# Two-layer modulated mixer and FFN network with residual layer norms

A Trainium2 kernel in raw Bass for eight cores, and a series of changes to it. Each change is traced through the code, then its result is given.

Each core takes eight tiles of 512 tokens through the four phases of `PHASES`, a gated mixer and a squared-ReLU FFN in each of two layers, with activations held transposed in SBUF and tile results passed between phases through `xs_d` in DRAM. Weight halves stream through a ring of six `WR` buffers, either cast on load from `wsl_d` or read from a bf16 copy in `wb_d` that earlier tiles have written. TensorE multiplies them with `hT`, `yT` or `h1T` into six rotating PSUM banks, while banks 6 and 7 collect layer-norm sums. `resid_evac` adds the residual into `pre`, `h_make` prepares the next item's `hT`, and the closing layer norm is queued in `later` and run in small steps inside the next item. Every `k.op` and `k.dma` names byte-range `Region` objects that record the last writer and the readers as semaphore counts, and waits are taken from those.

## The inputs

The reference program's inputs, by name, type and shape, before any split over the cores:

~~~text
x: float32 [16, 2048, 2048]
c: float32 [16, 2048]
w_mod: float32 [2, 2048, 12288]
b_mod: float32 [2, 12288]
w_in: float32 [2, 2048, 3584]
w_pool: float32 [2, 4, 128, 128]
ls_pool: float32 [2, 512]
conv_w: float32 [2, 31, 768]
conv_b: float32 [2, 768]
ln_conv_g: float32 [2, 768]
ln_conv_b: float32 [2, 768]
w_sgu: float32 [2, 6, 128, 128]
b_sgu: float32 [2, 6, 128]
ln_sgu_g: float32 [2, 768]
ln_sgu_b: float32 [2, 768]
w_out: float32 [2, 2048, 2048]
ln_mix_g: float32 [2, 2048]
ln_mix_b: float32 [2, 2048]
w_ff1: float32 [2, 2048, 8192]
w_ff2: float32 [2, 8192, 2048]
ln_ff_g: float32 [2, 2048]
ln_ff_b: float32 [2, 2048]
~~~

## The kernel

This version passes the check below. Parts that the changes do not touch are left out, as marked.

~~~python
import numpy as np
import concourse.bass as bass
import concourse.mybir as mybir
from concourse.bass_utils import run_bass_kernel_spmd
from contextlib import ExitStack
F32 = mybir.dt.float32
BF16 = mybir.dt.bfloat16
U8 = mybir.dt.uint8
I32 = mybir.dt.int32
F32R = mybir.dt.float32r
AF = mybir.ActivationFunctionType
ALU = mybir.AluOpType
D = 2048
KC = 16
T = 512
L_ALL = 2
SEQ = 2048
NSLOT = 44
SLOTE = 8192
ALPHA = (2.0 * L_ALL) ** 0.25
EPS = 1e-5
EPSM = EPS / (ALPHA * ALPHA)
NCORES = 8
NGC = 192
NTILE = 8
NR = 6
PHASES = [("M", 0), ("F", 0), ("M", 1), ("F", 1)]
class Sem:
    def __init__(self, h):
        self.h = h
        self.count = 0
class Region:
    _all = {}
    def __init__(self, space, lo, hi, name=""):
        self.space, self.lo, self.hi, self.name = space, lo, hi, name
        self.w = None
        self.r = {}
        self._ov = None
        self._ver = -1
        Region._all.setdefault(space, []).append(self)
    def overlaps(self):
        lst = Region._all[self.space]
        if self._ver != len(lst):
            self._ov = [o for o in lst if o.lo < self.hi and self.lo < o.hi]
            self._ver = len(lst)
        return self._ov
class Eng:
    def __init__(self, h, sem, is_pe=False):
        self.h, self.sem, self.is_pe = h, sem, is_pe
        self.known = {}
class K:
    def __init__(self, nc, es):
        self.nc, self.es = nc, es
        self.eng = {}
        for name, h in (("pe", nc.tensor), ("act", nc.scalar), ("dve", nc.vector),
                        ("pool", nc.gpsimd), ("sp", nc.sync)):
            self.eng[name] = Eng(h, self.newsem("e_" + name), is_pe=(name == "pe"))
    def newsem(self, name):
        return Sem(self.es.enter_context(self.nc.semaphore(name)))
    def _waits(self, E, reads, writes):
        deps = {}
        def add(tk):
            s, v = tk
            if deps.get(s, 0) < v:
                deps[s] = v
# ... lines 66 to 82 left out
    def op(self, eng, fn, reads=(), writes=(), inc=True):
        E = self.eng[eng]
        self._waits(E, reads, writes)
        ins = fn()
        v = E.sem.count + 1
        if inc:
            ins.then_inc(E.sem.h, 1)
            E.sem.count += 1
        for R in reads:
            if R.r.get(E.sem, 0) < v:
                R.r[E.sem] = v
        for R in writes:
            R.w = (E.sem, v)
            R.r = {}
        return ins
    def dma(self, q, out, in_, reads, writes, sem, **kw):
        E = self.eng[q]
        self._waits(E, reads, writes)
        ins = E.h.dma_start(out=out, in_=in_, **kw)
        ins.then_inc(sem.h, 16)
        sem.count += 16
        for R in reads:
            R.r[sem] = sem.count
        for R in writes:
            R.w = (sem, sem.count)
            R.r = {}
        return ins
    def dmas(self, q, pairs, reads, writes, sem):
        E = self.eng[q]
        self._waits(E, reads, writes)
        for out, in_ in pairs:
            E.h.dma_start(out=out, in_=in_).then_inc(sem.h, 16)
            sem.count += 16
        for R in reads:
            R.r[sem] = sem.count
        for R in writes:
            R.w = (sem, sem.count)
            R.r = {}
class Buf:
    def __init__(self, arena_ap, lo, nbytes, name):
        self.a, self.lo, self.nbytes, self.name = arena_ap, lo, nbytes, name
        self.reg = Region("sb", lo, lo + nbytes, name)
        self._subs = {}
    def v(self, dt, lo=0, n=None):
        esz = 4 if dt in (F32, I32, F32R) else (2 if dt == BF16 else 1)
        if n is None:
            n = (self.nbytes - lo) // esz
        return self.a[:, self.lo + lo:self.lo + lo + n * esz].bitcast(dt)
    def sub(self, lo, nbytes):
        key = (lo, nbytes)
        if key not in self._subs:
            self._subs[key] = Region("sb", self.lo + lo, self.lo + lo + nbytes, f"{self.name}[{lo}]")
        return self._subs[key]
NMS = 12
SLOT_COLS = [8192, 8192, 8192, 6144, 6144, 8192, 8192, 4096] + [8192] * 36
MOD_AFTER = {"M": [0, 2, 5, 6], "F": [15, 18, 21, 24]}
def _mod_plan():
    plan = {("M", 0, 0): [8, 9, 10, 11]}
    for t in range(6):
        plan[("M", 0, 1 + t)] = [12 + 2 * t, 13 + 2 * t]
    for t in range(6):
        plan[("F", 0, 2 + t)] = [24 + 4 * t + i for i in range(4)]
    return plan
def _cast_plan():
    plan, keep = {}, {}
    f0 = [NMS + s for s in range(32)]
    pre = f0[3::8]
    for i, g in enumerate(pre):
        plan[("M", 0, 2 + i)] = [g]
    for i, g in enumerate(g for g in f0 if g not in pre):
        keep[g] = (0, 1, 1, 2, 2, 3, 3)[i % 7]
    l1 = [NSLOT + s for s in range(NSLOT)]
    for ph, l, ti, n in [("F", 0, 3, 2)] + [("F", 0, t, 6) for t in range(4, 8)] + [("M", 1, t, 2) for t in range(8)]:
        plan[(ph, l, ti)], l1 = l1[:n], l1[n:]
    for g in list(range(NMS)) + l1:
        keep[g] = 0
    return plan, keep
def build_program():
    nc = bass.Bass("TRN2", target_bir_lowering=False)
    ntok = NTILE * T
    def dram(name, shape, dt, kind):
        return nc.dram_tensor(name, shape, dt, kind=kind).ap()
    x_d = dram("x", [ntok, D], F32, "ExternalInput")
    y_d = dram("y", [ntok, D], F32, "ExternalOutput")
    wsl_d = dram("wsl", [L_ALL * NSLOT * 128, SLOTE], F32, "ExternalInput")
    wmod_d = dram("wmod", [NGC // 4 * 128, 8192], F32, "ExternalInput")
    bmod_d = dram("bmod", [128, NGC], F32, "ExternalInput")
    c2_d = dram("c2", [128, 32], F32, "ExternalInput")
    NPP = L_ALL * (24 * 8 + 6 * 3 + 4 + 16 * 4 + 12)
# ... lines 172 to 174 left out
    wst_d = dram("wst", [128, L_ALL * 6 * 128], F32, "ExternalInput")
    wb_d = dram("wb", [L_ALL * NSLOT * 128, SLOTE], BF16, "Internal")
    HW = 32 + SEQ
    hb_d = dram("hb", [L_ALL * 2 * 6 * 128, HW], BF16, "Internal")
    xs_d = [None] + [dram(f"xs{i}", [NTILE * 128, KC * T], F32, "Internal") for i in range(1, 4)]
    Region._all = {}
    es = ExitStack()
    with es:
        k = K(nc, es)
        ARENA = 212800
        arena_t = es.enter_context(nc.sbuf_tensor("arena", [128, ARENA], U8))
        arena = arena_t[:, :]
        psum_t = es.enter_context(nc.psum_tensor("ps", [128, 8 * 512], F32))
        psum = psum_t[:, :]
        banks = [psum[:, i * 512:(i + 1) * 512] for i in range(8)]
        bank_r = [Region("ps", i * 2048, (i + 1) * 2048, f"bank{i}") for i in range(8)]
        rr = [0]
        def nextbank():
            i = rr[0] % 6
            rr[0] += 1
            return banks[i], bank_r[i]
        SUMB, SQB = 6, 7
        cur = [0]
        def alloc(name, nbytes):
            lo = (cur[0] + 63) // 64 * 64
            cur[0] = lo + nbytes
            assert cur[0] <= ARENA, (name, cur[0])
            return Buf(arena, lo, nbytes, name)
        HT = alloc("hT", 16384)
        PRE = alloc("pre", 32768)
        U0 = (cur[0] + 63) // 64 * 64
        cur[0] = U0 + 65536
        WR = [alloc(f"wr{i}", 8192) for i in range(NR)]
        uo = [U0]
        def ualloc(name, nbytes):
            lo = (uo[0] + 63) // 64 * 64
            uo[0] = lo + nbytes
            assert uo[0] <= U0 + 65536, (name, uo[0] - U0)
            return Buf(arena, lo, nbytes, name)
        YT = ualloc("yT", 16384)
        AT = ualloc("aT", 2 * 528 * 4)
        PT = ualloc("ptmp", 2 * 528 * 4)
        NR4 = 6
        R4 = Buf(arena, PRE.lo, NR4 * 4352, "r4")
        HC = Buf(arena, PT.lo, 3 * 1024, "hcT")
        VLN = Buf(arena, AT.lo, 4 * 768 * 2, "vln")
        assert PT.lo + PT.nbytes - AT.lo >= 4 * 768 * 2
        VG = Buf(arena, PRE.lo + 6 * 2048, 4 * 768 * 4, "vg")
        XT = [ualloc(f"xt{i}", 2048) for i in range(7)]
        XB = ualloc("xb", 4 * 2048)
        CW = ualloc("cw", 24 * 8 * 32 * 2)
        WMT = ualloc("wmt", 6 * 128 * 2)
        WPB = ualloc("wpb", 4 * 128 * 2)
        B2 = ualloc("b2", 6 * 128 * 4)
        WST32 = Buf(arena, XB.lo, 3072, "wst32")
        BSR = Buf(arena, XB.lo + 3072, 3072, "bsr")
        WP32 = Buf(arena, XB.lo + 6144, 2048, "wp32")
        H1 = Buf(arena, U0, 65536, "h1T")
        WMB = [Buf(arena, PRE.lo, 16384, "wmb0"), Buf(arena, PRE.lo + 16384, 16384, "wmb1"), HT]
        XN = WR[0:4]
        XI = alloc("xi", 4 * 2048)
        XR = alloc("xr", 4 * 2048)
        XO = alloc("xo", 2 * 2048)
        ACC = alloc("acc", 2 * 2048)
        ONE32 = alloc("one32", 512)
        TMPA = alloc("tmpa", 2048)
        FT = alloc("ft", 2 * 2048)
        XT += [alloc(f"xt{i}", 2048) for i in range(7, 10)]
        SQT = FT
        ID32 = alloc("id32", 512)
        I4 = alloc("i4", 128)
        ONEB = alloc("oneb", 256)
        PP = alloc("pp", NPP * 4)
        MOD2 = alloc("mod2", NGC * 2 * 4)
        DER = alloc("der", 4 * L_ALL * 32 * 4)
        INVC = alloc("invc", 4 * 16 * 4)
        AHALO = alloc("ahalo", 4 * 16 * 4)
        SMALL = alloc("small", 512)
        EPSB = alloc("eps", 16)
        BMD = alloc("bmd", NGC * 4)
        CSTAT = alloc("cstat", KC * 32 * 2)
        C2 = Buf(arena, FT.lo, 128, "c2")
        ONESF = ONE32
        IOTA = Buf(arena, FT.lo + 1024, 64, "iota")
        IOTF = Buf(arena, FT.lo + 1088, 64, "iotf")
# ... lines 260 to 268 left out
        def ppv(nm, l, i0=0, n=1):
            o, per = ppo[nm]
            a = o + l * per + i0
            return PP.v(F32)[:, a:a + n]
# ... lines 273 to 325 left out
        cw = CW.v(BF16).rearrange("p (g m) -> p g m", m=32)
        def prr(kc):
            return PRE.sub(kc * 2048, 2048)
        def hr(kc):
            return HT.sub(kc * 1024, 1024)
        def yr(kc):
            return YT.sub(kc * 1024, 1024)
        def h1r(j):
            return H1.sub(j * 1024, 1024)
        def hcr(c):
            return HC.sub(c % 3 * 1024, 1024)
        def atr(s):
            return AT.sub(s * 2112, 2112)
        def xir(s):
            return XI.sub(s * 2048, 2048)
        def xrr(s):
            return XR.sub(s * 2048, 2048)
        def xor_(s):
            return XO.sub(s * 2048, 2048)
        def vgr(s):
            return VG.sub(s * 3072, 3072)
        def smr(s):
            return SMALL.sub(s * 128, 128)
        def ftr(s):
            return FT.sub(s * 2048, 2048)
        for buf, src in ((C2, c2_d), (BMD, bmod_d), (PP, pp_d)):
# ... lines 352 to 356 left out
        def mod_all(l, m):
            gc = l * 96 + m * 16
            return mod2[:, gc * 2:(gc + 16) * 2].rearrange("p (k b) -> p k b", b=2)
        def modr(l, m):
            return MOD2.sub((l * 96 + m * 16) * 8, 128)
        def dr(idx, l):
            return DER.sub((idx * L_ALL + l) * 128, 128)
        def dv(idx, l):
            a = (idx * L_ALL + l) * 32
            return der[:, a:a + 32].rearrange("p (k b) -> p k b", b=2)
        def dsc(idx, l, kc, b):
            a = (idx * L_ALL + l) * 32 + kc * 2 + b
            return der[:, a:a + 1]
        def shv(l, m, kc, b):
            a = (l * 96 + m * 16 + kc) * 2 + b
            return mod2[:, a:a + 1]
# ... lines 373 to 385 left out
        def mod_fold():
# ... lines 387 to 390 left out
            for c4 in range(4):
                k.op("pe", lambda c4=c4, bank=bank: nc.tensor.matmul(
                    bank[:, c4 * 2:c4 * 2 + 2], lhsT=modt[:, c4 * 128:(c4 + 1) * 128], rhs=selb,
                    start=True, stop=True), [MODT, I4.reg], [bankr], inc=(c4 == 3))
            gc = grp * 4
            k.op("dve", lambda bank=bank, gc=gc: nc.vector.tensor_tensor(
                out=mod2[:, gc * 2:gc * 2 + 8].rearrange("p (c b) -> p c b", b=2),
                in0=bank[:, 0:8].rearrange("p (c b) -> p c b", b=2),
                in1=BMD.v(F32)[:, gc:gc + 4].unsqueeze(2).to_broadcast([128, 4, 2]), op=ALU.add),
                [bankr, BMD.reg], [MOD2.sub(gc * 8, 32)])
            l, m, q = grp // 24, (grp % 24) // 4, grp % 4
            if q == 3 and m in (1, 4):
                idx = S1M if m == 1 else S1F
                k.op("dve", lambda: nc.vector.tensor_scalar(out=dv(idx, l), in0=mod_all(l, m), scalar1=1.0,
                                                           scalar2=None, op0=ALU.add), [modr(l, m)], [dr(idx, l)])
            if q == 3 and m in (2, 5):
                idx = GMA if m == 2 else GFA
                k.op("dve", lambda: nc.vector.tensor_scalar(out=dv(idx, l), in0=mod_all(l, m), scalar1=1.0 / ALPHA,
                                                           scalar2=None, op0=ALU.mult), [modr(l, m)], [dr(idx, l)])
        stream = []
        for it in items:
            ph, l, ti = it
            mods = dict(zip(MOD_AFTER[ph], mod_plan.get(it, [])))
            for s in (0, 1, 2, 5, 3, 4, 6, 7, 8, 9, 10, 11) if ph == "M" else range(12, 44):
                stream += [("w", l, s, h, ti) for h in range(1 if s == 7 else 2)]
                if s in mods:
                    stream += [("mod", mods[s], h) for h in range(2)]
        st = {"issued": 0, "taken": 0}
        def half(s, h):
            n = 4096 if s == 7 else SLOT_COLS[s] // 2
            return slice(h * n, (h + 1) * n), n
        def w_issue():
            i = st["issued"]
            key = stream[i]
            rb_ = WR[i % NR]
            if key[0] == "mod":
                _, g, h = key
                k.dma("pool", rb_.v(BF16), wmod_d[g * 128:(g + 1) * 128, h * 4096:(h + 1) * 4096], [], [rb_.reg],
                      ringsem_sw[i % NR], max_dma_last_dim=8192)
            else:
                _, l, s, h, ti = key
                g = l * NSLOT + s
                cols, n = half(s, h)
                rows = slice(g * 128, (g + 1) * 128)
                if ti <= keep_at.get(g, -1):
                    k.dma("pool", rb_.v(BF16)[:, 0:n], wsl_d[rows, cols], [], [rb_.reg], ringsem_sw[i % NR],
                          max_dma_last_dim=8192)
                else:
                    assert R_slot[g, h].w is not None
                    k.dma("sp", rb_.v(BF16)[:, 0:n], wb_d[rows, cols], [R_slot[g, h]], [rb_.reg], ringsem[i % NR])
            st["issued"] += 1
        def w_get(*key, hold=0):
            i = st["taken"]
            assert stream[i][:len(key)] == key, (stream[i], key)
            while st["issued"] <= min(i + NR - 1 - hold, len(stream) - 1):
                w_issue()
            st["taken"] += 1
            if key[0] == "w":
                _, l, s, h, ti = stream[i]
                g = l * NSLOT + s
                if keep_at.get(g, -1) == ti:
                    cols, n = half(s, h)
                    k.dma("sp", wb_d[g * 128:(g + 1) * 128, cols], WR[i % NR].v(BF16)[:, 0:n], [WR[i % NR].reg],
                          [R_slot[g, h]], stsem[i % NR])
            return WR[i % NR]
        def mod_here(it, s):
            mods = dict(zip(MOD_AFTER[it[0]], mod_plan.get(it, [])))
            if s in mods:
                mod_fold()
                a = w_get("mod", mods[s], 0)
                mod_group(mods[s], a, w_get("mod", mods[s], 1, hold=1))
        casts = {"n": 0, "queue": [], "credit": 0.0, "rate": 0.0}
        def cast_tile(it, ticks):
            while casts["queue"]:
                cast_one()
            casts["queue"] = list(cast_plan.get(it, []))
            casts["credit"], casts["rate"] = 0.0, len(casts["queue"]) / (0.9 * ticks)
        def cast_one():
            g = casts["queue"].pop(0)
            s = castsem[casts["n"] % 8]
            casts["n"] += 1
            n = SLOT_COLS[g % NSLOT]
            rows = slice(g * 128, (g + 1) * 128)
            E = k.eng["pool"]
            if E.known.get(s, 0) < s.count:
                E.h.wait_ge(s.h, s.count)
                E.known[s] = s.count
            k.dma("pool", wb_d[rows, 0:n], wsl_d[rows, 0:n], [], [R_slot[g, 0], R_slot[g, 1]], s, max_dma_last_dim=8192)
        later = []
        def step(n=1):
            for _ in range(n):
                if later:
                    later.pop(0)()
        def tick(n=1):
            casts["credit"] += casts["rate"] * n
            while casts["queue"] and casts["credit"] >= 1.0:
                casts["credit"] -= 1.0
                cast_one()
        def ln_stats(nfeat, eps_col):
            inv = 1.0 / nfeat
            k.op("act", lambda: nc.scalar.activation(out=tmpa, in_=banks[SUMB], func=AF.Square, scale=inv),
                 [bank_r[SUMB]], [TMPA.reg])
            k.op("dve", lambda: nc.vector.scalar_tensor_tensor(out=tmpa, in0=banks[SQB], scalar=inv, in1=tmpa,
                                                              op0=ALU.mult, op1=ALU.subtract),
                 [bank_r[SQB], TMPA.reg], [TMPA.reg])
            k.op("act", lambda: nc.scalar.activation(out=tmpa, in_=tmpa, func=AF.Sqrt,
                                                    bias=epsb[:, eps_col:eps_col + 1], scale=1.0),
                 [TMPA.reg, EPSB.reg], [TMPA.reg])
            k.op("dve", lambda: nc.vector.reciprocal(out=banks[SQB], in_=tmpa), [TMPA.reg], [bank_r[SQB]])
        xocnt = [0]
        def main_ln(it):
            ph, l, ti = it
            gname, bname = ("lnmg", "lnmb") if ph == "M" else ("lnfg", "lnfb")
            pi = PHASES.index((ph, l))
            lastp = pi == len(PHASES) - 1
            def norm(kc):
                k.op("dve", lambda: nc.vector.scalar_tensor_tensor(
                    out=pre[:, kc, :], in0=banks[SUMB], scalar=-1.0 / D, in1=pre[:, kc, :],
                    op0=ALU.mult, op1=ALU.add), [prr(kc), bank_r[SUMB]], [prr(kc)])
                k.op("dve", lambda: nc.vector.tensor_tensor(out=pre[:, kc, :], in0=banks[SQB], in1=pre[:, kc, :],
                                                           op=ALU.mult), [prr(kc), bank_r[SQB]], [prr(kc)])
                k.op("act", lambda: nc.scalar.activation(
                    out=pre[:, kc, :], in_=pre[:, kc, :], func=AF.Identity,
                    scale=ppv(gname, l, kc), bias=ppv(bname, l, kc)), [prr(kc), PP.reg], [prr(kc)])
            def store(q):
                k.dma("act", xs_d[pi + 1][ti * 128:(ti + 1) * 128, q * 2048:(q + 1) * 2048],
                      PRE.v(F32)[:, q * 2048:(q + 1) * 2048], [prr(q * 4 + j) for j in range(4)],
                      [R_xs[pi + 1, ti, q * 4 + j] for j in range(4)], presem[q])
            def put(kc):
                bank, bankr = nextbank()
                for tb in range(4):
                    k.op("pe", lambda tb=tb: nc.tensor.transpose(
                        bank[:, tb * 128:(tb + 1) * 128], pre[:, kc, tb * 128:(tb + 1) * 128], id32),
                        [prr(kc), ID32.reg], [bankr], inc=(tb == 3))
                s = xocnt[0] % 2
                xocnt[0] += 1
                k.op("act", lambda: nc.scalar.activation(out=xo[:, s, :], in_=bank, func=AF.Copy), [bankr], [xor_(s)])
                k.dma("sp", y_d[ti * T:(ti + 1) * T, kc * 128:(kc + 1) * 128].rearrange("(b p) f -> p b f", p=128),
                      xo[:, s, :].rearrange("p (b f) -> p b f", f=128), [xor_(s)], [R_y[ti, kc]], xosem[s])
            def one(kc):
                norm(kc)
                if lastp and kc >= 2:
                    put(kc - 2)
                if not lastp and kc % 4 == 1 and kc > 1:
                    store(kc // 4 - 1)
            out = [lambda: ln_stats(float(D), 1)]
            out += [lambda kc=kc: one(kc) for kc in range(KC)]
            if lastp:
                out += [lambda: put(KC - 2), lambda: put(KC - 1)]
            else:
                out += [lambda: store(3)]
            return out
        def resid_evac(it, gidx, oc, bank, bankr):
            ph, l, ti = it
            b = ti * T // SEQ
            s = oc % 4
            res, resr = (XT[oc].v(F32), XT[oc].reg) if it[:2] == PHASES[0] else (xr_[:, s, :], xrr(s))
            k.op("dve", lambda: nc.vector.scalar_tensor_tensor(
                out=pre[:, oc, :], in0=bank, scalar=dsc(gidx, l, oc, b), in1=res,
                op0=ALU.mult, op1=ALU.add), [bankr, resr, dr(gidx, l)], [prr(oc)])
            sqd, sqr = (acc[:, 1, :], accr[1]) if oc == 0 else (ft[:, oc % 2, :], ftr(oc % 2))
            k.op("act", lambda: nc.scalar.activation(out=sqd, in_=pre[:, oc, :], func=AF.Square), [prr(oc)], [sqr])
            if oc == 1:
                k.op("pool", lambda: nc.gpsimd.tensor_tensor(out=acc[:, 0, :], in0=pre[:, 0, :], in1=pre[:, 1, :],
                                                            op=ALU.add), [prr(0), prr(1)], [accr[0]])
            if oc > 1:
                k.op("pool", lambda: nc.gpsimd.tensor_tensor(out=acc[:, 0, :], in0=acc[:, 0, :], in1=pre[:, oc, :],
                                                            op=ALU.add), [accr[0], prr(oc)], [accr[0]])
            if oc > 0:
                k.op("pool", lambda: nc.gpsimd.tensor_tensor(out=acc[:, 1, :], in0=acc[:, 1, :], in1=sqd,
                                                            op=ALU.add), [accr[1], sqr], [accr[1]])
        def stats():
            for i, bn in enumerate((SUMB, SQB)):
                k.op("pe", lambda i=i, bn=bn: nc.tensor.matmul(
                    banks[bn], lhsT=ONE32.v(F32), rhs=acc[:, i, :], start=True, stop=True),
                    [ONE32.reg, accr[i]], [bank_r[bn]])
        def resid_load(it, oc):
            ph, l, ti = it
            pi = PHASES.index((ph, l))
            if pi == 0:
                return
            s = oc % 4
            k.dma("sp", xr_[:, s, :], xs_d[pi][ti * 128:(ti + 1) * 128, oc * T:(oc + 1) * T],
                  [R_xs[pi, ti, oc]], [xrr(s)], xrsem[s])
        def h_load(it, kc):
            ph, l, ti = it
            pi = PHASES.index((ph, l))
            s = kc % 4
            if pi == 0:
                if s == 0:
                    q = kc // 4
                    buf = (XI, XB)[q % 2]
                    k.dma("sp", buf.v(F32).rearrange("p (b f) -> p b f", f=512),
                          x_d[ti * T:(ti + 1) * T, q * 512:(q + 1) * 512].rearrange("(b p) f -> p b f", p=128),
                          [], [buf.reg], xisem[q % 2])
            else:
                k.dma("sp", xi[:, s, :], xs_d[pi][ti * 128:(ti + 1) * 128, kc * T:(kc + 1) * T],
                      [R_xs[pi, ti, kc]], [xir(s)], xisem[s])
        def h_first(it):
            ahead = 8 if it[:2] == PHASES[0] else 4
            for kc in range(ahead):
                h_load(it, kc)
        def h_next(it, kc):
            if it[:2] != PHASES[0]:
                ahead = kc + 4
            else:
                ahead = kc + 5 if kc % 4 == 3 else KC
            if ahead < KC:
                h_load(it, ahead)
        def turn(kc):
            buf = (XI, XB)[kc // 4 % 2]
            bank, bankr = nextbank()
            for tb in range(4):
                c0 = tb * 512 + kc % 4 * 128
                k.op("pe", lambda tb=tb, c0=c0: nc.tensor.transpose(
                    bank[:, tb * 128:(tb + 1) * 128], buf.v(F32)[:, c0:c0 + 128], id32),
                    [buf.reg, ID32.reg], [bankr], inc=(tb == 3))
            return bank, bankr
        def h_make(it, kc):
            ph, l, ti = it
            pi = PHASES.index((ph, l))
            b = ti * T // SEQ
            s = kc % 4
            sidx, shm = (S1M, 0) if ph == "M" else (S1F, 3)
            if pi == 0:
                bank, bankr = turn(kc)
                src, srcr = XT[kc].v(F32), XT[kc].reg
                k.op("dve", lambda: nc.vector.tensor_copy(out=src, in_=bank), [bankr], [srcr])
            else:
                src, srcr = xi[:, s, :], xir(s)
            k.op("act", lambda: nc.scalar.activation(
                out=hT[:, kc, :], in_=src, func=AF.Identity, scale=dsc(sidx, l, kc, b), bias=shv(l, shm, kc, b)),
                [srcr, dr(sidx, l), modr(l, shm)], [hr(kc)])
        k.op("pool", lambda: nc.gpsimd.memset(ONESF.v(F32), 1.0), [], [ONESF.reg])
        k.op("pool", lambda: nc.gpsimd.affine_select(
            out=ID32.v(F32), in_=ONESF.v(F32), pattern=[[1, 128]], compare_op=ALU.is_equal,
            fill=0.0, base=0, channel_multiplier=-1), [ONESF.reg], [ID32.reg])
        for i in range(3):
            k.dma("pool", WMB[i].v(BF16), wmod_d[i * 128:(i + 1) * 128, :], [], [WMB[i].reg], wmsem[i],
                  max_dma_last_dim=8192)
        for tb in range(4):
# ... lines 632 to 661 left out
            def sums():
                for h0, n in ((0, 4), (4, 2)):
                    bank, bankr = nextbank()
                    k.op("pe", lambda: nc.tensor.matmul(
                        bank[:, 0:n * 128], lhsT=oneb, rhs=WMT.v(BF16)[:, h0 * 128:(h0 + n) * 128], start=True,
                        stop=True), [ONEB.reg, WMT.reg], [bankr])
                    for h in range(h0, h0 + n):
                        k.op("dve", lambda h=h: nc.vector.scalar_tensor_tensor(
                            out=b2[:, h, :], in0=bank[:, (h - h0) * 128:(h - h0 + 1) * 128], scalar=ppv("sgb", l, h),
                            in1=bsr[:, h, :], op0=ALU.mult, op1=ALU.add), [bankr, BSR.reg, PP.reg], [B2.reg])
            return sums
        sums0 = mixer_consts(0)
        def start_mod(grp):
            mod_group(grp, WMB[grp % 3])
            mod_fold()
            if grp + 3 < 8:
                g = grp + 3
                k.dma("pool", WMB[g % 3].v(BF16), wmod_d[g * 128:(g + 1) * 128, :], [], [WMB[g % 3].reg],
                      wmsem[g % 3], max_dma_last_dim=8192)
# ... lines 681 to 693 left out
        for kc in range(KC):
# ... lines 695 to 698 left out
            else:
                k.op("dve", lambda kc=kc: nc.vector.tensor_scalar(
                    out=hT[:, kc, :], in0=XT[kc].v(F32), scalar1=dsc(S1M, 0, kc, 0), scalar2=shv(0, 0, kc, 0),
                    op0=ALU.mult, op1=ALU.add), [XT[kc].reg, dr(S1M, 0), modr(0, 0)], [hr(kc)])
        def mm16(bank, bankr, wbuf, c, src, srcr, order=None):
            wv = wbuf.v(BF16)
            order = order or range(KC)
            for ki, kc in enumerate(order):
                e0 = (c % 2 * 16 + kc) * 128
                k.op("pe", lambda ki=ki, kc=kc, e0=e0: nc.tensor.matmul(
                    bank, lhsT=wv[:, e0:e0 + 128], rhs=src[:, kc, :], start=(ki == 0), stop=(ki == KC - 1)),
                    [wbuf.reg, srcr(kc)], [bankr], inc=(ki == KC - 1))
        def mm32(bank, bankr, wbuf, h, src, srcr):
            wv = wbuf.v(BF16)
            for j in range(32):
                kc = h * 32 + j
                k.op("pe", lambda j=j, kc=kc: nc.tensor.matmul(
                    bank, lhsT=wv[:, j * 128:(j + 1) * 128], rhs=src[:, kc, :], start=(kc == 0), stop=(kc == 63)),
                    [wbuf.reg, srcr(kc)], [bankr], inc=(j == 31))
        def mixer(it, nxt):
# ... lines 719 to 722 left out
            sums = (sums0 if l == 0 else mixer_consts(l)) if ti == 0 else None
            def keep(c):
                r0, t0 = ((l * 2 + b) * 6 + c) * 128, 32 + (ti * T) % SEQ
                k.dma("sp", hb_d[r0:r0 + 128, t0:t0 + T], hcT[:, c % 3, :], [hcr(c)], [R_hb[l, ti, c]], hbsem[c % 3])
            def spread(c):
                n = c
                assert len(later) <= (11, 7, 7, 3, 3, 0)[c]
                r0, t0 = ((l * 2 + b) * 6 + c) * 128, 32 + (ti * T) % SEQ
                rows = hb_d[r0:r0 + 128, :].rearrange("(g p) t -> p g t", p=32)
                reg = R4.sub(n * 4352, 4352)
                if seq_start:
                    k.op("pool", lambda: nc.gpsimd.memset(r4[:, n, :, 4:36], 0.0), [], [reg])
                    k.dmas("sp", [(r4[32 * sh:32 * sh + 32, n, :, 32 + sh:544], rows[:, :, t0:t0 + T - sh])
                                  for sh in range(4)], [R_hb[l, ti, c]], [reg], r4sem[n])
                else:
                    k.dmas("sp", [(r4[32 * sh:32 * sh + 32, n, :, 4:544], rows[:, :, t0 - 28 - sh:t0 + T - sh])
                                  for sh in range(4)], [R_hb[l, ti - 1, c], R_hb[l, ti, c]], [reg], r4sem[n])
            SPREAD_AT = {5: 0, 7: 1, 8: 2, 9: 3, 11: 4}
            for ci in range(12):
                if ci % 2 == 0:
                    wbuf = w_get("w", l, ci // 4, ci // 2 % 2)
                c = ci // 2
                bank, bankr = nextbank()
                mm16(bank, bankr, wbuf, ci, hT, hr)
                fr = ftr(c % 2)
                if ci % 2 == 0:
                    k.op("act", lambda: nc.scalar.activation(out=ft[:, c % 2, :], in_=bank, func=AF.Sigmoid),
                         [bankr], [fr])
                else:
                    k.op("dve", lambda: nc.vector.tensor_tensor(
                        out=hcT[:, c % 3, :], in0=bank, in1=ft[:, c % 2, :], op=ALU.mult), [bankr, fr], [hcr(c)])
                if ci > 0:
                    step(2)
                tick()
                if ci % 2 == 1:
                    keep(c)
                if ci in SPREAD_AT:
                    spread(SPREAD_AT[ci])
                if ci % 4 == 1:
                    mod_fold()
                if ci == 5 and sums:
                    sums()
                if ci % 4 == 3:
                    mod_here(it, ci // 4)
            while later:
                step()
            def pool_scan(g):
                s = g % 2
# ... lines 771 to 774 left out
                while c < w:
                    dst, dstr = ptmp[:, i % 2, :], PT.sub((i % 2) * 2112, 2112)
                    k.op("dve", lambda src=src, dst=dst, c=c: nc.vector.tensor_tensor(
                        out=dst[:, 2 * c - 1:528], in0=src[:, 2 * c - 1:528], in1=src[:, c - 1:528 - c],
                        op=ALU.add), [srcr], [dstr])
                    src, srcr = dst, dstr
                    c *= 2
# ... lines 782 to 794 left out
            def pool_map(g):
                bank, bankr = nextbank()
                k.op("pe", lambda: nc.tensor.matmul(bank, lhsT=wpb[:, g, :], rhs=yT[:, g, :], start=True, stop=True),
                     [WPB.reg, yr(g)], [bankr])
                k.op("act", lambda: nc.scalar.activation(
                    out=yT[:, g, :], in_=bank, func=AF.Identity, scale=ppv("ls", l, g), bias=0.0),
                    [bankr, PP.reg], [yr(g)])
# ... lines 802 to 852 left out
                def cstats(c=c, sr_=sr_):
                    k.op("pe", lambda: nc.tensor.matmul(banks[SUMB], lhsT=oneb, rhs=yT[:, 4 + c, :],
                                                       start=(c == 0), stop=(c == 5)),
                         [ONEB.reg, yr(4 + c)], [bank_r[SUMB]], inc=(c == 5))
                    k.op("pe", lambda: nc.tensor.matmul(banks[SQB], lhsT=oneb, rhs=sqt[:, c % 2, :],
                                                       start=(c == 0), stop=(c == 5)),
                         [ONEB.reg, sr_], [bank_r[SQB]], inc=(c == 5))
# ... lines 860 to 864 left out
            def conv_norm(c):
                k.op("dve", lambda: nc.vector.scalar_tensor_tensor(
                    out=pre[:, c, :], in0=banks[SUMB], scalar=-1.0 / 768.0, in1=yT[:, 4 + c, :],
                    op0=ALU.mult, op1=ALU.add), [yr(4 + c), bank_r[SUMB]], [prr(c)])
                k.op("dve", lambda: nc.vector.tensor_tensor(out=pre[:, c, :], in0=banks[SQB],
                                                           in1=pre[:, c, :], op=ALU.mult),
                     [prr(c), bank_r[SQB]], [prr(c)])
            def conv_act(c):
                k.op("act", lambda: nc.scalar.activation(
                    out=yT[:, 4 + c, :], in_=pre[:, c, :], func=AF.Silu,
                    scale=ppv("lncg", l, c), bias=ppv("lncb", l, c)), [prr(c), PP.reg], [yr(4 + c)])
            cnorm = [cpend[0], lambda: ln_stats(768.0, 0)] + [lambda c=c: conv_norm(c) for c in range(6)]
            wz = [w_get("w", l, 3 + i // 2, i % 2, hold=i) for i in range(4)]
            SMR = [SMALL.sub(0, 384)]
# ... lines 879 to 908 left out
            for tb in range(4):
                k.op("dve", lambda tb=tb: nc.vector.tensor_scalar(
                    out=vln[:, tb, :], in0=vg[:, tb, :], scalar1=small[:, 64 + 2 * tb:65 + 2 * tb],
                    scalar2=small[:, 76 + tb:77 + tb], op0=ALU.subtract, op1=ALU.mult),
                    [vgr(tb)] + SMR, [VLN.sub(tb * 1536, 1536)])
            for h in range(6):
                if h % 2 == 0:
                    wbuf = w_get("w", l, 6 + h // 4, h // 2 % 2)
                bank, bankr = nextbank()
                mm16(bank, bankr, wbuf, h, hT, hr)
                k.op("act", lambda: nc.scalar.activation(out=yT[:, 10 + h, :], in_=bank, func=AF.Gelu),
                     [bankr], [yr(10 + h)])
                if h == 2:
                    if nxt:
                        h_first(nxt)
                    for oc in range(4):
                        resid_load(it, oc)
# ... lines 926 to 932 left out
            korder = [4, 5, 6, 7, 8, 9, 0, 1, 2, 3, 10, 11, 12, 13, 14, 15]
            for oc in range(KC):
                if oc % 2 == 0:
                    wbuf = w_get("w", l, 8 + oc // 4, oc // 2 % 2)
                bank, bankr = nextbank()
                mm16(bank, bankr, wbuf, oc, yT, yr, order=korder)
                resid_evac(it, GMA, oc, bank, bankr)
                if oc + 4 < KC:
                    resid_load(it, oc + 4)
                if nxt:
                    h_make(nxt, oc)
                    h_next(nxt, oc)
                tick()
            later.append(stats)
            later.extend(main_ln(it))
        def ffn(it, nxt):
            ph, l, ti = it
            cast_tile(it, 128)
            for j in range(64):
                if j % 2 == 0:
                    wbuf = w_get("w", l, 12 + j // 4, j // 2 % 2)
                bank, bankr = nextbank()
                mm16(bank, bankr, wbuf, j, hT, hr)
                fr = ftr(j % 2)
                k.op("act", lambda: nc.scalar.activation(out=ft[:, j % 2, :], in_=bank, func=AF.Square), [bankr], [fr])
                k.op("dve", lambda: nc.vector.scalar_tensor_tensor(
                    out=h1T[:, j, :], in0=bank, scalar=0.0, in1=ft[:, j % 2, :], op0=ALU.is_gt, op1=ALU.mult),
                    [bankr, fr], [h1r(j)])
                if j > 0:
                    step()
                tick()
                if j % 4 == 1:
                    mod_fold()
                if j % 4 == 3:
                    mod_here(it, 12 + j // 4)
                if j == 56:
                    if nxt:
                        h_first(nxt)
                    for oc in range(4):
                        resid_load(it, oc)
            while later:
                step()
            mod_fold()
            for oc in range(KC):
                bank, bankr = nextbank()
                for h in range(2):
                    mm32(bank, bankr, w_get("w", l, 28 + oc, h), h, h1T, h1r)
                resid_evac(it, GFA, oc, bank, bankr)
                if oc + 4 < KC:
                    resid_load(it, oc + 4)
                if nxt:
                    h_make(nxt, oc)
                    h_next(nxt, oc)
                tick(4)
            later.append(stats)
            later.extend(main_ln(it))
        for n, it in enumerate(items):
            nxt = items[n + 1] if n + 1 < len(items) else None
            (mixer if it[0] == "M" else ffn)(it, nxt)
        while later:
            step()
        for s_ in xosem:
            nc.sync.wait_ge(s_.h, s_.count)
        assert st["taken"] == len(stream) == st["issued"]
    return nc
def _chunk_a(W, col):
    return W[:, col:col + 128].reshape(16, 128, 128).transpose(1, 0, 2).reshape(128, 2048)
def _slots_for_layer(w_in, w_out, w_ff1, w_ff2):
    sl = np.zeros((NSLOT, 128, SLOTE), np.float32)
    def put(s0, W, cols):
        for ci, col in enumerate(cols):
            sl[s0 + ci // 4][:, (ci % 4) * 2048:(ci % 4 + 1) * 2048] = _chunk_a(W, col)
    gv = []
    for c in range(6):
        gv += [1280 + 128 * c, 512 + 128 * c]
    put(0, w_in, gv)
    for half in range(2):
        c0 = 2816 + 384 * half
        sl[3 + half][:, :16 * 384] = w_in[:, c0:c0 + 384].reshape(16, 128, 384).transpose(1, 0, 2).reshape(128, 6144)
    put(5, w_in, [128 * g for g in range(4)] + [2048 + 128 * c for c in range(6)])
    put(8, w_out, [oc * 128 for oc in range(16)])
# ... lines 1014 to 1027 left out
    def pch(a, n):
        return f(a).reshape(L_ALL, n, 128).transpose(2, 0, 1)
# ... lines 1030 to 1041 left out
def _main_maps(sh, xs, batches):
    maps = []
    for r in range(len(xs)):
        c2 = np.ascontiguousarray(sh["cT"].reshape(128, 16, 16)[:, :, list(batches[r])].reshape(128, 32))
        maps.append({"x": xs[r], "wsl": sh["slots"], "wmod": sh["wmod"], "bmod": sh["bmod"], "c2": c2,
                     "pp": sh["pp"], "bsr": sh["bsr"], "wp": sh["wp"], "wst": sh["wst"]})
    return maps
def kernel(**inputs):
    x = np.asarray(inputs["x"], dtype=np.float32)
    B, S_, D_ = x.shape
    sh = _prep_shared(inputs)
    xs = [np.ascontiguousarray(x[2 * r:2 * r + 2].reshape(2 * S_, D_)) for r in range(NCORES)]
    nc = build_program()
    res = run_bass_kernel_spmd(nc, _main_maps(sh, xs, [(2 * r, 2 * r + 1) for r in range(NCORES)]),
                               core_ids=list(range(NCORES)))
    out = np.stack([np.asarray(res.results[r]["y"], dtype=np.float32).reshape(2, S_, D_) for r in range(NCORES)])
    return out.reshape(B, S_, D_)
~~~

## The check

Each version is built for the chip and then run in the instruction-level simulator with its race detector on. The run must end, and the outputs must be finite and agree with the reference within bounds. A version can fail by a data race (a PSUM bank conflict among them), a semaphore race, a deadlock, NaN or inf, wrong values, a read of memory that it has not written, or a refusal by the build. The simulator fills memory that was never written with NaN and refuses most reads of bytes that still belong to an earlier tile.

## Change 1, to the kernel above

~~~diff
--- before.py
+++ after.py
@@ -151,10 +151,15 @@
         plan[("M", 0, 2 + i)] = [g]
     for i, g in enumerate(g for g in f0 if g not in pre):
         keep[g] = (0, 1, 1, 2, 2, 3, 3)[i % 7]
-    l1 = [NSLOT + s for s in range(NSLOT)]
-    for ph, l, ti, n in [("F", 0, 3, 2)] + [("F", 0, t, 6) for t in range(4, 8)] + [("M", 1, t, 2) for t in range(8)]:
-        plan[(ph, l, ti)], l1 = l1[:n], l1[n:]
-    for g in list(range(NMS)) + l1:
+    l1 = [NSLOT + s for s in range(NMS)]
+    f1 = [NSLOT + NMS + s for s in range(32)]
+    for i, g in enumerate(g for j, g in enumerate(f1) if j % 2):
+        keep[g] = i % 4
+    l1 += f1[0::2]
+    for ti, n in ((3, 2), (4, 6), (5, 7), (6, 7), (7, 6)):
+        plan[("F", 0, ti)], l1 = l1[:n], l1[n:]
+    assert not l1
+    for g in range(NMS):
         keep[g] = 0
     return plan, keep
 def build_program():
@@ -216,12 +221,12 @@
         PT = ualloc("ptmp", 2 * 528 * 4)
         NR4 = 6
         R4 = Buf(arena, PRE.lo, NR4 * 4352, "r4")
-        HC = Buf(arena, PT.lo, 3 * 1024, "hcT")
         VLN = Buf(arena, AT.lo, 4 * 768 * 2, "vln")
         assert PT.lo + PT.nbytes - AT.lo >= 4 * 768 * 2
         VG = Buf(arena, PRE.lo + 6 * 2048, 4 * 768 * 4, "vg")
         XT = [ualloc(f"xt{i}", 2048) for i in range(7)]
         XB = ualloc("xb", 4 * 2048)
+        HC = Buf(arena, XB.lo, 3 * 1024, "hcT")
         CW = ualloc("cw", 24 * 8 * 32 * 2)
         WMT = ualloc("wmt", 6 * 128 * 2)
         WPB = ualloc("wpb", 4 * 128 * 2)
@@ -417,7 +422,7 @@
                     stream += [("mod", mods[s], h) for h in range(2)]
         st = {"issued": 0, "taken": 0}
         def half(s, h):
-            n = 4096 if s == 7 else SLOT_COLS[s] // 2
+            n = SLOT_COLS[s] // (1 if s == 7 else 2)
             return slice(h * n, (h + 1) * n), n
         def w_issue():
             i = st["issued"]
@@ -463,19 +468,19 @@
         def cast_tile(it, ticks):
             while casts["queue"]:
                 cast_one()
-            casts["queue"] = list(cast_plan.get(it, []))
+            casts["queue"] = [(g, h) for g in cast_plan.get(it, []) for h in range(1 if g % NSLOT == 7 else 2)]
             casts["credit"], casts["rate"] = 0.0, len(casts["queue"]) / (0.9 * ticks)
         def cast_one():
-            g = casts["queue"].pop(0)
+            g, h = casts["queue"].pop(0)
             s = castsem[casts["n"] % 8]
             casts["n"] += 1
-            n = SLOT_COLS[g % NSLOT]
+            cols, n = half(g % NSLOT, h)
             rows = slice(g * 128, (g + 1) * 128)
             E = k.eng["pool"]
             if E.known.get(s, 0) < s.count:
                 E.h.wait_ge(s.h, s.count)
                 E.known[s] = s.count
-            k.dma("pool", wb_d[rows, 0:n], wsl_d[rows, 0:n], [], [R_slot[g, 0], R_slot[g, 1]], s, max_dma_last_dim=8192)
+            k.dma("pool", wb_d[rows, cols], wsl_d[rows, cols], [], [R_slot[g, h]], s, max_dma_last_dim=8192)
         later = []
         def step(n=1):
             for _ in range(n):
@@ -597,6 +602,12 @@
                 ahead = kc + 5 if kc % 4 == 3 else KC
             if ahead < KC:
                 h_load(it, ahead)
+        def h_turns(it, oc):
+            if not it:
+                return ()
+            if it[:2] == PHASES[0]:
+                return (oc,)
+            return range(0 if oc == 0 else oc + 2, min(oc + 3, KC))
         def turn(kc):
             buf = (XI, XB)[kc // 4 % 2]
             bank, bankr = nextbank()
@@ -939,9 +950,9 @@
                 resid_evac(it, GMA, oc, bank, bankr)
                 if oc + 4 < KC:
                     resid_load(it, oc + 4)
-                if nxt:
-                    h_make(nxt, oc)
-                    h_next(nxt, oc)
+                for kc in h_turns(nxt, oc):
+                    h_make(nxt, kc)
+                    h_next(nxt, kc)
                 tick()
             later.append(stats)
             later.extend(main_ln(it))
@@ -980,9 +991,9 @@
                 resid_evac(it, GFA, oc, bank, bankr)
                 if oc + 4 < KC:
                     resid_load(it, oc + 4)
-                if nxt:
-                    h_make(nxt, oc)
-                    h_next(nxt, oc)
+                for kc in h_turns(nxt, oc):
+                    h_make(nxt, kc)
+                    h_next(nxt, kc)
                 tick(4)
             later.append(stats)
             later.extend(main_ln(it))
~~~

The change revises which layer-1 slots are cast ahead or kept, casts by half slot, moves HC from PT to XB, and lets h_make run two chunks ahead through h_turns. Two things are to be checked: whether every wb_d half that w_issue reads has an earlier write under its R_slot, and whether HC's lifetime in XB stays clear of WST32, BSR and the x loads.

The layer-1 list is 12 mixer slots and then the 16 of `f1[0::2]`; the lists for ("F", 0, 3) to ("F", 0, 7) take 2 + 6 + 7 + 7 + 6 = 28. The mixer slots are done in ("F", 0, 5). The last 6 slots are 12 halves and earn 12 / 0.9 credits over the 128 ticks of ffn, so they go out in their own tile. The other 16 are kept at tiles 0 to 3: `w_issue` reads `wsl_d` up to that tile, and `w_get` stores the half in it. Every `wb_d` read follows a write under its `R_slot`.

`HC` is 3072 bytes at `XB.lo`, the bytes of `WST32`; `BSR` starts where it ends. `mixer_consts` is called before the `ci` loop, and the deferred `sums` reads `WMT` and `BSR`. `h_first(nxt)` loads `XB` after all six `keep` DMAs, and `turn(15)` reads it before the next tile writes `hcT`. `hcr(c)` and `buf.reg` overlap in bytes, so both hand-overs are ordered.

Verdict: it passes the check.

Result: the version passed the check.

## Change 2, on top of change 1

~~~diff
--- before.py
+++ after.py
@@ -139,7 +139,7 @@
 def _mod_plan():
     plan = {("M", 0, 0): [8, 9, 10, 11]}
     for t in range(6):
-        plan[("M", 0, 1 + t)] = [12 + 2 * t, 13 + 2 * t]
+        plan[("M", 0, 2 + t)] = [12 + 2 * t, 13 + 2 * t]
     for t in range(6):
         plan[("F", 0, 2 + t)] = [24 + 4 * t + i for i in range(4)]
     return plan
@@ -148,7 +148,7 @@
     f0 = [NMS + s for s in range(32)]
     pre = f0[3::8]
     for i, g in enumerate(pre):
-        plan[("M", 0, 2 + i)] = [g]
+        plan[("M", 0, 4 + i)] = [g]
     for i, g in enumerate(g for g in f0 if g not in pre):
         keep[g] = (0, 1, 1, 2, 2, 3, 3)[i % 7]
     l1 = [NSLOT + s for s in range(NMS)]
@@ -159,8 +159,8 @@
     for ti, n in ((3, 2), (4, 6), (5, 7), (6, 7), (7, 6)):
         plan[("F", 0, ti)], l1 = l1[:n], l1[n:]
     assert not l1
-    for g in range(NMS):
-        keep[g] = 0
+    for i, g in enumerate((0, 1, 2, 5, 3, 4, 6, 7, 8, 9, 10, 11)):
+        keep[g] = (1, 0, 2)[i % 3]
     return plan, keep
 def build_program():
     nc = bass.Bass("TRN2", target_bir_lowering=False)
@@ -491,10 +491,12 @@
             while casts["queue"] and casts["credit"] >= 1.0:
                 casts["credit"] -= 1.0
                 cast_one()
-        def ln_stats(nfeat, eps_col):
+        def ln_stats(nfeat, eps_col, extra=None):
             inv = 1.0 / nfeat
             k.op("act", lambda: nc.scalar.activation(out=tmpa, in_=banks[SUMB], func=AF.Square, scale=inv),
                  [bank_r[SUMB]], [TMPA.reg])
+            if extra:
+                extra()
             k.op("dve", lambda: nc.vector.scalar_tensor_tensor(out=tmpa, in0=banks[SQB], scalar=inv, in1=tmpa,
                                                               op0=ALU.mult, op1=ALU.subtract),
                  [bank_r[SQB], TMPA.reg], [TMPA.reg])
@@ -564,11 +566,21 @@
             if oc > 0:
                 k.op("pool", lambda: nc.gpsimd.tensor_tensor(out=acc[:, 1, :], in0=acc[:, 1, :], in1=sqd,
                                                             op=ALU.add), [accr[1], sqr], [accr[1]])
+        hl = XI.v(BF16)[:, 0:2048].rearrange("p (i j t) -> p i j t", j=2, t=T)
+        hlr = [XI.sub(i * 2048, 2048) for i in range(2)]
+        def parts():
+            for i in range(2):
+                k.op("act", lambda i=i: nc.scalar.activation(out=hl[:, i, 0, :], in_=acc[:, i, :], func=AF.Copy),
+                     [accr[i]], [hlr[i]])
+                k.op("pool", lambda i=i: nc.gpsimd.tensor_tensor(out=hl[:, i, 1, :], in0=acc[:, i, :],
+                                                                in1=hl[:, i, 0, :], op=ALU.subtract),
+                     [accr[i], hlr[i]], [hlr[i]])
         def stats():
             for i, bn in enumerate((SUMB, SQB)):
-                k.op("pe", lambda i=i, bn=bn: nc.tensor.matmul(
-                    banks[bn], lhsT=ONE32.v(F32), rhs=acc[:, i, :], start=True, stop=True),
-                    [ONE32.reg, accr[i]], [bank_r[bn]])
+                for j in range(2):
+                    k.op("pe", lambda i=i, j=j, bn=bn: nc.tensor.matmul(
+                        banks[bn], lhsT=oneb, rhs=hl[:, i, j, :], start=(j == 0), stop=(j == 1)),
+                        [ONEB.reg, hlr[i]], [bank_r[bn]], inc=(j == 1))
         def resid_load(it, oc):
             ph, l, ti = it
             pi = PHASES.index((ph, l))
@@ -762,8 +774,7 @@
                 else:
                     k.op("dve", lambda: nc.vector.tensor_tensor(
                         out=hcT[:, c % 3, :], in0=bank, in1=ft[:, c % 2, :], op=ALU.mult), [bankr, fr], [hcr(c)])
-                if ci > 0:
-                    step(2)
+                step((1, 0)[ci] if ci < 2 else 2)
                 tick()
                 if ci % 2 == 1:
                     keep(c)
@@ -954,7 +965,7 @@
                     h_make(nxt, kc)
                     h_next(nxt, kc)
                 tick()
-            later.append(stats)
+            later.extend((parts, stats))
             later.extend(main_ln(it))
         def ffn(it, nxt):
             ph, l, ti = it
@@ -969,7 +980,7 @@
                 k.op("dve", lambda: nc.vector.scalar_tensor_tensor(
                     out=h1T[:, j, :], in0=bank, scalar=0.0, in1=ft[:, j % 2, :], op0=ALU.is_gt, op1=ALU.mult),
                     [bankr, fr], [h1r(j)])
-                if j > 0:
+                if j != 1:
                     step()
                 tick()
                 if j % 4 == 1:
@@ -995,7 +1006,7 @@
                     h_make(nxt, kc)
                     h_next(nxt, kc)
                 tick(4)
-            later.append(stats)
+            later.extend((parts, stats))
             later.extend(main_ln(it))
         for n, it in enumerate(items):
             nxt = items[n + 1] if n + 1 < len(items) else None
~~~

The change delays some mod, cast and keep entries, and feeds stats from two bf16 parts of acc that a new step, parts, places in XI. Two things are to be checked: whether hl in XI is free of h_load data from parts until the matmuls of stats have read it, and whether later is short enough at each spread for its assertion and R4's overlap with PRE.

`hl` covers the first 4096 bytes of `XI`, its slots 0 and 1. Every `h_make` that reads `XI` runs in the `oc` loop, before `later.extend((parts, stats))`. `parts` is popped at `ci == 0` or `j == 0`, and `stats` at `ci == 2` or `j == 2`. The next `XI` load is `h_first`: in the mixer it comes after `while later:`, in ffn at `j == 56`, where at most 21 entries have been gone since `j == 21`. `hlr` stands in the reads of the matmuls, so that load also waits for them.

Ahead of every mixer but the first, `later` holds 2 + 1 + 16 + 1 = 20 entries. One is popped at `ci == 0`, none at 1, then two each: 11 remain at `ci == 5`, 7 at 7, 5 at 8, 3 at 9 and 0 at 11, against limits 11, 7, 7, 3 and 3. With 11 left `store(0)` is issued, so chunks 0 to 3 are out and `R4` slot 0 needs 0 to 2. With 7 left chunks 4 to 7 are out, which covers slots 1 and 2; with 3 left chunks 8 to 11 are, which covers slots 3 and 4.

Verdict: it passes the check.

Result: the version passed the check.

## Change 3, on top of change 1

This one passes the check and is taken as given; a later change starts from it.

~~~diff
--- before.py
+++ after.py
@@ -991,7 +991,7 @@
                 resid_evac(it, GFA, oc, bank, bankr)
                 if oc + 4 < KC:
                     resid_load(it, oc + 4)
-                for kc in h_turns(nxt, oc):
+                for kc in range(0 if oc == 0 else oc + 2, min(oc + 3, KC) if nxt else 0):
                     h_make(nxt, kc)
                     h_next(nxt, kc)
                 tick(4)
~~~

## Change 4, on top of change 3

~~~diff
--- before.py
+++ after.py
@@ -950,7 +950,7 @@
                 resid_evac(it, GMA, oc, bank, bankr)
                 if oc + 4 < KC:
                     resid_load(it, oc + 4)
-                for kc in h_turns(nxt, oc):
+                for kc in range(0 if oc == 0 else oc + 2, min(oc + 3, KC) if nxt else 0):
                     h_make(nxt, kc)
                     h_next(nxt, kc)
                 tick()
~~~

The change replaces the h_turns call in mixer with an inline range that runs h_make two chunks ahead whatever the phase of nxt. Two things are to be checked: whether each XT[oc] still holds the current tile's residual when resid_evac reads it, and whether the loads that h_first and h_next issue into XI and XB arrive ahead of the h_make that reads them.

For tiles 0 to 6 of ("M", 0), `nxt` is again a ("M", 0) tile. In that phase `resid_evac` takes `XT[oc]` as `res`, and `h_make` with `pi == 0` copies the next tile's transposed x into `XT[kc]`, the same buffers. At `oc` 0, `resid_evac` reads `XT[0]`; then the range gives `kc` 0, 1 and 2, and DVE overwrites `XT[0]`, `XT[1]` and `XT[2]`. At `oc` 1, `resid_evac` reads `XT[1]`, which by now holds tile `ti + 1`. From there each `oc` overwrites `XT[oc + 2]`, two turns ahead of its reader. Fifteen of the sixteen residual chunks belong to the wrong tile.

The loads hold: `h_first` fills `XI` and `XB` with quarters 0 and 1, `h_next` at `kc` 3 and 7 loads quarters 2 and 3 after the last `turn` on the quarter that each buffer held, and `kc` still rises by one.

Both uses of `XT[kc].reg` are declared, so the overwrite is ordered and no race arises. `pre` simply adds another tile's x, its layer norm spreads that over all chunks, and `xs_d[1]` carries wrong values to the end.

Verdict: it gives wrong values.

Result: the version gave wrong values.

~~~text
output 0 (16, 2048, 2048): relative error 1.269e+00 (under 2e-2 is asked for); farthest at (9, 486, 1291): -4.629878520965576 for 3.223019599914551
~~~

## Change 5, on top of change 2

~~~diff
--- before.py
+++ after.py
@@ -510,10 +510,19 @@
             gname, bname = ("lnmg", "lnmb") if ph == "M" else ("lnfg", "lnfb")
             pi = PHASES.index((ph, l))
             lastp = pi == len(PHASES) - 1
+            last = it == items[-1]
+            def centre():
+                k.op("act", lambda: nc.scalar.activation(out=ft[:, 0, :], in_=banks[SUMB], func=AF.Copy, scale=1.0 / D),
+                     [bank_r[SUMB], TMPA.reg], [ftr(0)])
             def norm(kc):
-                k.op("dve", lambda: nc.vector.scalar_tensor_tensor(
-                    out=pre[:, kc, :], in0=banks[SUMB], scalar=-1.0 / D, in1=pre[:, kc, :],
-                    op0=ALU.mult, op1=ALU.add), [prr(kc), bank_r[SUMB]], [prr(kc)])
+                if last and kc % 2:
+                    k.op("pool", lambda: nc.gpsimd.tensor_tensor(
+                        out=pre[:, kc, :], in0=pre[:, kc, :], in1=ft[:, 0, :], op=ALU.subtract),
+                        [prr(kc), ftr(0)], [prr(kc)])
+                else:
+                    k.op("dve", lambda: nc.vector.scalar_tensor_tensor(
+                        out=pre[:, kc, :], in0=banks[SUMB], scalar=-1.0 / D, in1=pre[:, kc, :],
+                        op0=ALU.mult, op1=ALU.add), [prr(kc), bank_r[SUMB]], [prr(kc)])
                 k.op("dve", lambda: nc.vector.tensor_tensor(out=pre[:, kc, :], in0=banks[SQB], in1=pre[:, kc, :],
                                                            op=ALU.mult), [prr(kc), bank_r[SQB]], [prr(kc)])
                 k.op("act", lambda: nc.scalar.activation(
@@ -540,7 +549,7 @@
                     put(kc - 2)
                 if not lastp and kc % 4 == 1 and kc > 1:
                     store(kc // 4 - 1)
-            out = [lambda: ln_stats(float(D), 1)]
+            out = [lambda: ln_stats(float(D), 1, centre if last else None)]
             out += [lambda kc=kc: one(kc) for kc in range(KC)]
             if lastp:
                 out += [lambda: put(KC - 2), lambda: put(KC - 1)]
@@ -980,7 +989,7 @@
                 k.op("dve", lambda: nc.vector.scalar_tensor_tensor(
                     out=h1T[:, j, :], in0=bank, scalar=0.0, in1=ft[:, j % 2, :], op0=ALU.is_gt, op1=ALU.mult),
                     [bankr, fr], [h1r(j)])
-                if j != 1:
+                if j > 0:
                     step()
                 tick()
                 if j % 4 == 1:
@@ -1002,11 +1011,11 @@
                 resid_evac(it, GFA, oc, bank, bankr)
                 if oc + 4 < KC:
                     resid_load(it, oc + 4)
-                for kc in h_turns(nxt, oc):
-                    h_make(nxt, kc)
-                    h_next(nxt, kc)
+                if nxt:
+                    h_make(nxt, oc)
+                    h_next(nxt, oc)
                 tick(4)
-            later.extend((parts, stats))
+            later.append(stats)
             later.extend(main_ln(it))
         for n, it in enumerate(items):
             nxt = items[n + 1] if n + 1 < len(items) else None
~~~

The change adds centre and the Pool subtraction for the last item, puts ffn's h_make back in step with oc, skips ffn's first step, and queues only stats after ffn. Two things are to be checked: whether ft[:, 0, :] keeps the mean until its last Pool read, and whether hl holds the split of the current acc whenever stats runs.

The last item's closures run in the closing `while later:` loop, where no mixer or ffn body writes `ft`. `ln_stats`, `norm` and `put` write `tmpa`, `pre`, `xo` and PSUM, so the eight Pool subtractions find the mean in place.

`stats` no longer reads `acc` but `hl`, the first 4096 bytes of `XI`, and the split of `acc` is put there by `parts` alone. The mixer queues both; ffn now queues `stats` without `parts`. During ("F", 0, 0), `h_first` and `h_next` load the next tile's fp32 chunks, and after the `oc` loop slots 0 and 1 of `XI` hold chunks 12 and 13. In ("F", 0, 1), `if j > 0:` pops `stats` at `j == 1`.

Its first matmul takes 1024 bytes per partition, 256 fp32 words, as 512 bf16 elements. Half of these are low mantissa halves, 32768 over 128 partitions, and an arbitrary 16-bit pattern has an all-ones bf16 exponent once in 256. NaN therefore enters the matmul against `oneb`, and each such column of `banks[SUMB]` is NaN on all rows.

Verdict: it produces NaN or inf.

Result: the version produced NaN or inf.

~~~text
NonfiniteError: arena has 128 nan elements, 0.1953125%
~~~
